# A change to a kernel

A Trainium2 kernel in raw Bass. Each change is traced through the code before it is run; then its result is given, and at the end why.

## The inputs

From the reference program:

~~~python
D_MODEL = 1024
BATCH = 1
SEQ = 512
DEPTH = 1
MEM_LEN = 256
FOX_HEADS = 8
FOX_HEAD_DIM = 64
DSA_HEADS = 8
DSA_HEAD_DIM = 64
IDX_HEADS = 8
IDX_DIM = 64
MEM_HEADS = 4
MEM_HEAD_DIM = 128
BRANCH_WIDTH = 512
N_BRANCHES = 3
D_FF = 2816
ROPE_THETA = 10000.0
Q_BLOCK = 128
TOPK_MAX = 256
EPS = 1e-6
SPLIT_SIZES = (
    BRANCH_WIDTH, BRANCH_WIDTH, BRANCH_WIDTH,
    FOX_HEADS,
    BRANCH_WIDTH, DSA_HEAD_DIM, DSA_HEAD_DIM,
    IDX_HEADS * IDX_DIM, IDX_DIM, IDX_HEADS,
    BRANCH_WIDTH,
    N_BRANCHES * D_MODEL,
)
SPLIT_POINTS = tuple(int(v) for v in np.cumsum(SPLIT_SIZES)[:-1])
D_IN = int(sum(SPLIT_SIZES))
D_MIX = D_MODEL
C_CONV = D_MIX // 2
C_POOL = D_MIX - C_CONV
CONV_HEADS = 8
CONV_WIDTH = 31
POOL_WINDOWS = (2, 4, 8, 16)
N_POOL_GROUPS = len(POOL_WINDOWS)
POOL_GROUP = C_POOL // N_POOL_GROUPS
D_IN_2 = 2 * C_CONV + C_POOL
D_FF_2 = ((8 * D_MODEL // 3 + 255) // 256) * 256
RMS_EPS = 1e-6
LN_EPS = 1e-5
_drawn_inputs = setup_inputs
def setup_inputs(seed=0):
    out = dict(first_inputs(seed))
    for name, value in second_inputs(seed + 1).items():
        if name != "x":
            out[name + "_2"] = value
    return out
def setup_inputs(seed=0):
    import zlib
    import numpy as np
    out = dict(_drawn_inputs(seed))
    spreads = {}
    factors = {'ffn1_norm': 4.72,
     'mix_norm': 4.511,
     'mem_norm': 8.0,
     'fox_q_norm': 8.0,
     'fox_k_norm': 8.0,
     'dsa_q_norm': 8.0,
     'dsa_k_norm': 8.0,
     'mem_q_norm': 8.0,
     'mem_k_norm': 8.0,
     'ffn2_norm': 6.614,
     'b_in_2': 38.186,
     'b_dw_2': 20.163,
     'ln_g_2': 84.683,
     'ln_b_2': 200.0,
     'g_mix_2': 8.0,
     's_pool_2': 8.0,
     'g_ffn_2': 8.0}
    for name, (base, spread) in spreads.items():
        noise = np.random.default_rng([zlib.crc32(name.encode()), seed]).standard_normal(out[name].shape)
        drawn = base * np.exp(spread * noise) if base else spread * noise
        out[name] = __import__('jax').numpy.asarray(drawn.astype(out[name].dtype))
    for name, factor in factors.items():
        out[name] = (out[name] * factor).astype(out[name].dtype)
    return out
~~~

## The kernel

This version passes the check below. Parts that the changes do not touch are left out, as marked.

~~~python
from contextlib import ExitStack
import numpy as np
import concourse.bass as bass
from concourse import mybir
ALU = mybir.AluOpType
ACT = mybir.ActivationFunctionType
F32 = mybir.dt.float32
F32R = mybir.dt.float32r
I32 = mybir.dt.int32
P = 128
D = 1024
S = 512
MEM = 256
DK = D // P
BW = 512
BK = BW // P
HEADS = 8
HD = 64
# ... lines 19 to 23 left out
TAPS = 31
# ... lines 25 to 28 left out
MASKED = -1.0e30
TAKEN = -3.0e38
TURN_RAD = float(2 * np.pi)
TURN_PARTS = (6.28125, 0.0019378662109375, -2.562999725341797e-06, 3.968374517882012e-09)
ROUNDER = 1.5 * 2.0 ** 23
# ... lines 34 to 39 stand in the diff
N_GU, N_DN, N_IN, N_BR, N_WO, N_IN2, N_WO2 = 2 * FC, FC, len(IN_STEPS) + GATES, 12, 8, 12, 8
U_GU1 = 0
U_DN1 = U_GU1 + N_GU
U_IN = U_DN1 + N_DN
U_BR = U_IN + N_IN
# ... lines 45 to 64 left out
NV = sum(n for _, n in VEC_COLS.values())
# ... lines 66 to 71 left out
ITEMS = ([("idx", h, q, (q + 1) * P) for q in range(1, QB) for h in range(HEADS)]
# ... lines 73 to 95 left out
def build(nc, T):
    ctx = ExitStack()
    with ctx:
# ... lines 99 to 106 left out
        raw = at("raw_weights", [P, RING, DK * P], F32)
        wl = at("weights_low", [P, RING, DK * P], F32R, raw_at)
        wh = at("weights_high", [P, RING, DK * P], F32R)
        h = at("residual", [P, DK, S], F32)
        x_at = base[0]
        xh = at("input_high", [P, DK, S], F32R)
        xl = at("input_low", [P, DK, S], F32R)
# ... lines 114 to 148 left out
        vec = at("vectors", [P, NV], F32)
        ident = at("identity", [P, P], F32)
        ones = at("ones", [P, P], F32)
        bd = at("ones_by_head", [P, P], F32)
        cmask = at("causal_mask", [P, S], F32)
# ... lines 154 to 158 left out
        km = at("mem_k", [P, 4, MEM], F32)
# ... lines 160 to 169 left out
        tiles = [at(f"tile{i}", [P, S], F32) for i in range(9)]
        ident_r = at("identity_rounded", [P, P], F32R)
        mask_r = at("causal_mask_rounded", [P, P], F32R, big + 28 * K2 + 1536)
        assert base[0] <= 229368, base[0]
        def v(name, c=0):
            o = VEC_COLS[name][0] + c
            return vec[:, o:o + 1]
# ... lines 177 to 194 left out
        bank = [ctx.enter_context(nc.psum_tensor(f"bank{i}", [P, S], F32)) for i in range(8)]
        sems = {}
        def sem(name):
            if name not in sems:
                sems[name] = ctx.enter_context(nc.semaphore(name))
            return sems[name]
        raw_loaded = [sem(f"raw_loaded{i}") for i in range(RING)]
        high_done, low_done, unit_done = sem("high_done"), sem("low_done"), sem("unit_done")
        t_in, sq_in, halves = [tiles[i] for i in (0, 1, 2, 5)], tiles[3:5], tiles[6:8]
        soft, probs_t, cum = [*tiles[2:5], tiles[8]], tiles[5:7], tiles[8]
        fbias = [tiles[0], tiles[1], cos, sin]
        score_banks = bank[2:5]
        proj = [bank[0], bank[1], bank[7]]
        pooled = tiles[4:8]
        ln_sq = [tiles[0][:, :], tiles[1][:, :], tiles[2][:, :], tiles[3][:, :]]
        tap_sums, conv_bank, maps = {0: bank[2], 1: bank[4]}, bank[6], [bank[5], bank[4]]
        NORM = ("fq", "fk", "dk", "dq", "mq", "km")
        ROPE = ("iq", "ik", "dq", "dk")
        TURN = ("fv", "vm", "ik", "dk")
        INPUTS = ("ffn1", "mix", "ffn2", "mix2", "ffn3", "final")
        NORMS = ("ffn1", "mix", "mem", "ffn2", "mix2", "ln", "ffn3", "final")
        def fed(name, m):
            return INPUTS.index(name) * DK + m + 1
# ... lines 218 to 224 stand in the diff
            return sum(k in kinds for k in steps[:j + 1])
        def chunk_of(steps, j):
            return steps[:j].count(steps[j])
        def tokens(kind):
            return MEM if kind in ("km", "vm") else S
        def heads(kind):
            return 1 if kind in ("mq", "km") else 2
# ... lines 232 to 240 left out
        def chunk_parts(c):
            return (och[:, c - 8, :], ocl[:, c - 8, :]) if c >= 8 else (xh[:, c, :], xl[:, c, :])
# ... lines 243 to 249 left out
        POOL_SQUARES = 5
        MEM_STEP = 0
        SEARCH0 = HEADS // 2
        def gate_unit(g):
            return U_IN + len(IN_STEPS) + g
        def gates_at(n):
            return [g for g in range(GATES) if GATE_STEP[g] + 1 == n]
        def stacked_part(c, b, s):
            return stacked[s * BLOCK:(s + 1) * BLOCK, STACK * (c - 1) + b, TAPS - s:TAPS - s + S]
        def glu_part(c, b):
            return glu[b * BLOCK:(b + 1) * BLOCK, c, TAPS - 1:]
# ... lines 261 to 277 stand in the diff
                    for s in range(RING):
                        sp.wait_ge(unit_done, i * RING + (s - RING + 1))
                        sp.dma_start(raw[:, s, :], T["weights"][bass.ds(i * RING + s, 1)].rearrange("a p n -> p (a n)")
                                     ).then_inc(raw_loaded[s], 16)
            weights(1, U_IN2 // RING)
            for u in range(U_IN2 // RING * RING, U_WO2 // RING * RING + 2 * RING):
                sp.wait_ge(unit_done, u - RING + 1)
                sp.dma_start(raw[:, u % RING, :], T["weights"][u]).then_inc(raw_loaded[u % RING], 16)
                for c in STACKED:
                    if u == U_IN2 + 2 * c + 6:
                        sp.wait_ge(sem("glu_done"), c + 1)
                        for b in range(STACK // 2):
                            for s in range(STACK):
                                sp.dma_start(stacked_part(c, b, s), glu_part(c, b)).then_inc(sem(f"stacked_low{c}"), 16)
            weights(U_WO2 // RING + 2, UNITS // RING)
            for m in range(DK):
                sp.wait_ge(sem("out_ready"), m + 1)
                sp.dma_start(T["out_t"][:, m, :], out_t[:, m, :]).then_inc(sem("out_stored"), 16)
            sp.wait_ge(sem("out_stored"), 16 * DK)
        @block.gpsimd
        def _(pool):
            def low_part(u, i=None):
                pool.wait_ge(high_done, u + 1 if i is None else i * RING + (u + 1))
                pool.tensor_tensor(wl[:, u % RING, :], raw[:, u % RING, :], wh[:, u % RING, :].bitcast(F32),
                                   ALU.subtract).then_inc(low_done, 1)
            def low_parts(first, end):
                start, stop = -(-first // RING), end // RING
                for u in range(first, start * RING):
                    low_part(u)
                with pool.Fori(start, stop) as i:
                    for s in range(RING):
                        low_part(s, i)
                for u in range(stop * RING, end):
                    low_part(u)
            added_up = [0]
            def add_square(total, square):
                pool.tensor_tensor(total, total, square, ALU.add).then_inc(sem("squares_added"), 1)
                added_up[0] += 1
                pool.wait_ge(sem("squares_added"), added_up[0])
            def add_squares(name):
# ... lines 318 to 327 stand in the diff
                m = j - MEM_STEP - 4
                if 1 <= m < DK:
                    pool.wait_ge(sem("mem_square"), m + 1)
                    add_square(mem_in[:, 0, :], mem_in[:, m, :])
                i = j - 2
                if IN_STEPS[i] in NORM:
                    k, n = upto_step(IN_STEPS, NORM, i), tokens(IN_STEPS[i])
                    pool.wait_ge(sem("in_square_high"), k)
                    pool.tensor_tensor(sq_low[k % 2][:, 0:n], sq_in[k % 2][:, 0:n], sq_high[k % 2][:, 0:n].bitcast(F32),
                                       ALU.subtract).then_inc(sem("in_square_low"), 1)
            for g in range(GATES):
                low_part(gate_unit(g) + 2)
                pool.wait_ge(sem("gates_out"), g + 1)
                pool.tensor_tensor(gate_slot(g), gate_slot(g), rstd[:, :], ALU.mult).then_inc(sem("gates_scaled"), 1)
            low_parts(U_BR + 2, U_GU2 + 2)
            add_squares("ffn2")
            low_parts(U_GU2 + 2, U_IN2 + 2)
            add_squares("mix2")
            low_parts(U_IN2 + 2, U_GU3 + 2)
            add_squares("ffn3")
            low_parts(U_GU3 + 2, UNITS)
            add_squares("final")
        @block.tensor
        def _(pe):
            def products(out, u, k, rh, rl, start, stop):
                w = slice(k * P, (k + 1) * P)
# ... lines 354 to 364 stand in the diff
                    if first and m == held[0]:
                        pe.wait_ge(sem(held[1]), held[2])
                    mm = products(bank[m][:, :], u, m, rh, rl, bool(first), False)
                mm.then_inc(unit_done, 1)
            def spread_last(name, u, first, second):
                pe.wait_ge(low_done, u + 2)
                for m in range(DK):
                    mm = products(bank[m][:, :], u, m, *first, False, False)
                    if m == DK - 1:
                        mm.then_inc(unit_done, 1)
                    mm = products(bank[m][:, :], u + 1, m, *second, False, True)
                    mm.then_inc(sem(f"{name}_gathered") if m < DK - 1 else unit_done, 1)
            def pair_start(name, u0, out0, out1):
                for k in range(DK + 3):
# ... lines 379 to 386 stand in the diff
                                pe.wait_ge(sem("residual_added"), added(name, 1))
# ... lines 388 to 398 stand in the diff
                mm.then_inc(sem("norm_sum"), 1)
            def spread_factor(name):
                pe.wait_ge(sem("norm_inverse"), nth(name))
                for b in range(QB):
                    mm = pe.matmul(bank[5][:, b * P:(b + 1) * P], root[:, 1, b:b + 1].to_broadcast([P, P]),
                                   ident[:, :], start=True, stop=True)
# ... lines 405 to 413 stand in the diff
                        for g in range(2):
                            project(u0 + 2 * c + g, bank[2 * c + g][:, :], xh, xl, i * 4 + (u0 + 2 * c + g + 1))
            def down(name, feed, u0):
                pe.wait_ge(sem(f"{feed}_factor"), 1)
                pe.wait_ge(sem(f"{name}_split"), 3)
                for f in range(2):
                    spread_unit(u0 + f, hh[:, f, :], hl[:, f, :], u0 + f + 1, first=(4, 5, 6, 7, 0, 1, 2, 3) if f == 0 else (), held=(0, f"{name}_banks", FC))
                pe.wait_ge(sem(f"{name}_split"), FC)
                with pe.Fori(0, (FC - 6) // 4) as i:
                    for c in range(4):
                        f = bass.ds(i * 4 + (c + 2), 1)
                        spread_unit(u0 + 2 + c, hh[:, f, :].rearrange("p a n -> p (a n)"),
                                    hl[:, f, :].rearrange("p a n -> p (a n)"), i * 4 + (u0 + c + 3))
                pe.wait_ge(sem(f"{name}_split"), FC + 1)
                for f in range(FC - 4, FC - 2):
                    spread_unit(u0 + f, hh[:, f, :], hl[:, f, :], u0 + f + 1)
                spread_last(name, u0 + FC - 2, (hh[:, FC - 2, :], hl[:, FC - 2, :]), (hh[:, FC - 1, :], hl[:, FC - 1, :]))
            def stepped(fill):
                n_steps = len(IN_STEPS)
                for j in range(2, n_steps + FLUSH):
                    if j == 2:
                        pair_start("mix", U_IN, proj[0][:, :], proj[1][:, :])
                    if j < n_steps:
# ... lines 437 to 443 left out
                        rh, rl = (mem_h, mem_l) if n == MEM else (xh, xl)
# ... lines 445 to 481 left out
                    if j == MEM_STEP + 11:
                        pe.wait_ge(sem("squares_added"), squares("mix") + DK - 1)
                        for b in range(MEM // P):
                            mm = pe.matmul(bank[6][:, b:b + 1], mem_in[:, 0, b * P:(b + 1) * P], ones[:, 0:1],
                                           start=True, stop=True)
                        mm.then_inc(sem("norm_sum"), 1)
                    if j == MEM_STEP + 12:
                        pe.wait_ge(sem("norm_inverse"), nth("mem"))
                        for b in range(MEM // P):
# ... lines 491 to 496 stand in the diff
                for g in range(GATES):
                    u = gate_unit(g)
                    if g == 0:
                        pe.wait_ge(sem("in_taken"), len(IN_STEPS))
                    for k in range(DK):
                        for part in range(3):
                            if k == 0 and part == 0:
                                pe.wait_ge(low_done, u + 1)
                                if g >= 2:
                                    pe.wait_ge(sem("gates_out"), g - 1)
                            w = slice(k * P, (k + 1) * P)
                            mm = pe.matmul(bank[g % 2][:, :], (wl if part == 1 else wh)[:, u % RING, w],
                                           (xl if part == 2 else xh)[:, k, :],
                                           start=(k == 0 and part == 0), stop=(k == DK - 1 and part == 2))
                            if k == DK - 1 and part == 2:
                                mm.then_inc(unit_done, 1)
                            elif g == GATES - 1 and part == 2:
# ... lines 514 to 530 left out
            def scores(p):
                kind, _, _, ext = ITEMS[2 * p]
# ... lines 533 to 539 left out
                for part in range(parts):
                    for n in (2 * p, 2 * p + 1):
                        left, right = score_operands(n)
                        cols = slice(part * size, part * size + size)
# ... lines 544 to 591 left out
            def branch(m, n):
# ... lines 593 to 596 left out
                for k in range(BK):
                    b = (m * 3 + n) * BK + k
                    if b % DK == 0:
                        pe.wait_ge(low_done, U_BR + b // DK + 1)
                    if m == 0:
                        pe.wait_ge(sem("out_split"), n * BK + k + 1)
                    rh, rl, o = ((xh, xl, 0), (xh, xl, 4), (och, ocl, 0))[n]
                    mm = products(bank[3 * (m % 2) + n][:, :], U_BR + b // DK, b % DK,
                                  rh[:, o + k, :], rl[:, o + k, :], k == 0, k == BK - 1)
                    if b % DK == DK - 1:
                        mm.then_inc(unit_done, 1)
# ... lines 608 to 672 left out
            def pool_half(first, end):
                for b in range(first, end):
                    u, (k, m) = U_WO2 + b // DK, POOL_HALF[b]
                    if b % DK == 0:
                        pe.wait_ge(low_done, u + 1)
# ... lines 678 to 684 left out
                    if b % DK == DK - 1:
                        mm.then_inc(unit_done, 1)
# ... lines 687 to 721 left out
            gate_up("g3", "ffn3", U_GU3)
            down("g3", "ffn3", U_DN3)
            pe.wait_ge(sem("residual_added"), added("final", 4))
            sums("final")
            pe.wait_ge(sem("residual_added"), added("final", 5))
            spread_factor("final")
        @block.scalar
        def _(act):
            def high(u, i=None):
                wait, trip = (lambda c: c) if i is None else (lambda c: i * 4 + c), u // RING + 1
                act.wait_ge(raw_loaded[u % RING], 16 * trip if i is None else i * 16 + 16 * trip)
                if u >= RING or i is not None:
                    act.wait_ge(unit_done, wait(u - RING + 1))
                act.copy(wh[:, u % RING, :], raw[:, u % RING, :]).then_inc(high_done, 1)
# ... lines 736 to 745 stand in the diff
                               ).then_inc(sem("norm_root"), 1)
            def feed(name, gain, u_last):
                after(u_last)
                for m in range(DK):
                    act.wait_ge(sem("residual_added"), added(name, m))
                    feed_chunk(name, gain, m)
            def take_gates(n, cast=True):
                for g in gates_at(n):
                    if cast:
                        after(gate_unit(g))
                    act.wait_ge(unit_done, gate_unit(g) + 1)
                    act.copy(gate_slot(g), bank[g % 2][:, :]).then_inc(sem("gates_out"), 1)
            def stepped():
                n_steps = len(IN_STEPS)
                for j in range(n_steps + FLUSH):
                    take_gates(j - n_steps - FLUSH)
                    if j < n_steps:
                        after(U_IN + j)
# ... lines 764 to 775 left out
                    if 0 <= i < n_steps and IN_STEPS[i] in NORM:
# ... lines 777 to 779 left out
                        act.activation(norm_banks[k % 2][:, 0:n], norm_banks[k % 2][:, 0:n], ACT.Sqrt, bias=eps[:, 0:1],
                                       scale=float(heads(kind)) / P).then_inc(sem("in_rooted"), 1)
                    if j == 2:
# ... lines 783 to 785 left out
                        act.activation(forget[:, 1], forget[:, 1], ACT.Exp, scale=-1.0).then_inc(sem("act_own"), 1)
# ... lines 787 to 801 left out
                    if 0 <= i < n_steps and IN_STEPS[i] in ROPE:
# ... lines 803 to 809 left out
                        for to in range(0, HD if kind in ("dk", "ik") else P, half):
                            of = to + (half if to % HD == 0 else -half)
                            mm = act.copy(halves[k % 2][to:to + half, :], t_in[i % 4][of:of + half, :])
                        mm.then_inc(sem("in_rotated"), 1)
                    if j == 7:
                        act.wait_ge(sem("forget_out"), 1)
                        act.dma_start(T["forget_sums"], cum[0:HEADS, :]).then_inc(sem("forget_stored"), 16)
                    for t, step in ((ki, 0), (kd, IN_STEPS.index("dk"))):
                        if j == step + 4:
                            act.wait_ge(sem("in_roped"), upto_step(IN_STEPS, ROPE, step))
                            act.dma_start(t[HD:P, :], t[0:HD, :]).then_inc(sem("shared_keys"), 16)
# ... lines 821 to 834 stand in the diff
                        act.copy(hh[:, f, :].rearrange("p a n -> p (a n)"), tiles[2 + c][:, :]
                                 ).then_inc(sem(f"{name}_high"), 1)
                pair(None)
                with act.Fori(1, FC // 2) as i:
                    pair(i)
            def rotary_tables():
# ... lines 841 to 844 left out
                act.activation(cos[:, :], turns[:, :], ACT.Sin, bias=eps[:, 2:3], scale=-1.0
                               ).then_inc(sem("sine"), 1)
            def down(u0, loads=(), between=None):
                for f in range(2):
                    after(u0 + f)
                if between:
                    between()
                with act.Fori(0, (FC - 6) // 4) as i:
                    for c in range(4):
                        after(u0 + 2 + c, i)
                for f in range(FC - 4, FC - 2):
                    after(u0 + f)
# ... lines 857 to 871 stand in the diff
            feed("mix", "mix_norm", U_IN - 1)
            stepped()
            def bias(hd):
                act.dma_start(fbias[hd % 4][:, :], T["forget_sums"][hd, :].partition_broadcast(P)
# ... lines 876 to 882 left out
            def take_turned(p):
                for n in (2 * (p - TURN_LAG), 2 * (p - TURN_LAG) + 1):
# ... lines 885 to 888 left out
                    act.copy(probs_t[s % 2][:, 0:ext], bank[5 + s % 2][:, 0:ext]).then_inc(sem("turned_out"), 1)
            for p in range(LAST):
# ... lines 891 to 910 left out
                if ends_chunk(p - WEIGH_LAG):
                    c = chunk_id(2 * (p - WEIGH_LAG))
                    act.wait_ge(sem("weighed"), 2 * (p - WEIGH_LAG - IDX_PAIRS) + 2)
                    act.copy(chunk_home(c), heads_bank[:, :]).then_inc(sem("heads_out"), 1)
# ... lines 915 to 922 left out
                for c in SPLITS.get(p, ()):
# ... lines 924 to 926 left out
                    elif c == DK - 1:
                        act.wait_ge(unit_done, U_BR)
                    else:
                        act.wait_ge(sem("out_split"), 8)
                    act.copy(chunk_parts(c)[0], chunk_home(c)).then_inc(sem("out_high"), 1)
# ... lines 932 to 943 left out
            for u in range(U_BR, U_BR + N_BR):
                if u >= U_BR + 2:
                    after(u)
                for m in range(DK):
                    if U_BR + (12 * m + 11) // DK == u:
                        act.wait_ge(sem("merge_summed"), m + 1)
                        act.copy(mgh[:, m, :], tiles[3 + m % 2][:, :]).then_inc(sem("merged_high"), 1)
# ... lines 951 to 972 left out
            def map_high(i):
                g = WINDOW_OF[i]
                act.wait_ge(sem("pool_out"), i + 1)
                act.copy(wo2_high[:, 4 + g, :], ymix_pool[:, g, :]).then_inc(sem("mixed_high"), 1)
# ... lines 977 to 1002 left out
            for c in range(4):
                act.wait_ge(sem("centred"), c + 1)
                act.activation(ln_sq[c], conv[:, c, :], ACT.Square).then_inc(sem("ln_square"), 1)
# ... lines 1006 to 1010 left out
            for c in range(4):
# ... lines 1012 to 1014 left out
                act.copy(wo2_high[:, c, :], ymix[:, c, :]).then_inc(sem("mixed_high"), 1)
# ... lines 1016 to 1025 left out
        def _(dve):
# ... lines 1027 to 1031 left out
            def low(name, gain, m):
                dve.wait_ge(sem("input_high"), fed(name, m))
                dve.scalar_tensor_tensor(out=xl[:, m, :], in0=h[:, m, :], scalar=v(gain, m),
                                         in1=xh[:, m, :].bitcast(F32), op0=ALU.mult, op1=ALU.subtract
                                         ).then_inc(sem("input_low"), 1)
# ... lines 1037 to 1039 left out
            def total_squares(name):
                for i, m in enumerate((*range(POOL_SQUARES + 1, DK), 0)):
                    if m:
                        dve.wait_ge(sem("input_square"), fed(name, m))
                    else:
                        dve.wait_ge(sem("squares_added"), squares(name))
# ... lines 1046 to 1054 stand in the diff
                dve.wait_ge(sem(f"{name}_factor"), 1)
            def feed(name, gain, gathered, u_last, share, parts=True):
                for m in range(DK):
                    if m < DK - 1:
                        dve.wait_ge(sem(f"{gathered}_gathered"), m + 1)
                    else:
                        dve.wait_ge(unit_done, u_last + 1)
                    dve.scalar_tensor_tensor(out=h[:, m, :], in0=bank[m][:, :], scalar=share,
                                             in1=h[:, m, :], op0=ALU.mult, op1=ALU.add
                                             ).then_inc(sem("residual_added"), 1)
                    if parts and m:
                        low(name, gain, m - 1)
                if parts:
                    low(name, gain, DK - 1)
            def gate_up(name, u0):
                dve.sem_inc(sem(f"{name}_split"), 1)
                with dve.Fori(0, FC // 2) as i:
                    for c in range(2):
                        one = i * 2 + (c + 1)
                        dve.wait_ge(unit_done, i * 4 + (u0 + 2 * c + 1))
                        dve.tensor_tensor(tiles[c][:, :], bank[2 * c][:, :], rstd[:, :], ALU.mult
                                          ).then_inc(sem(f"{name}_gate"), 1)
                        dve.wait_ge(unit_done, i * 4 + (u0 + 2 * c + 2))
                        dve.wait_ge(sem(f"{name}_split"), one)
                        dve.tensor_tensor(tiles[2 + c][:, :], bank[2 * c + 1][:, :], rstd[:, :], ALU.mult
                                          ).then_inc(sem(f"{name}_banks"), 1)
                        dve.wait_ge(sem(f"{name}_silu"), one)
                        dve.wait_ge(sem(f"{name}_banks"), one)
                        dve.tensor_tensor(tiles[2 + c][:, :], tiles[2 + c][:, :], tiles[c][:, :], ALU.mult
                                          ).then_inc(sem(f"{name}_act"), 1)
                        dve.wait_ge(sem(f"{name}_high"), one)
                        f = bass.ds(i * 2 + c, 1)
                        dve.tensor_tensor(hl[:, f, :].rearrange("p a n -> p (a n)"), tiles[2 + c][:, :],
                                          hh[:, f, :].rearrange("p a n -> p (a n)").bitcast(F32), ALU.subtract
                                          ).then_inc(sem(f"{name}_split"), 1)
            def stepped():
                n_steps = len(IN_STEPS)
                for j in range(n_steps + FLUSH):
                    if j - MEM_STEP == 12:
                        inverse("mem", MEM // P)
                    if j < n_steps:
# ... lines 1096 to 1101 left out
                        dve.wait_ge(unit_done, U_IN + j + 1)
# ... lines 1103 to 1106 left out
                    if 0 <= i < n_steps and IN_STEPS[i] in TURN:
# ... lines 1108 to 1110 left out
                        src = bank[4 + k % 2][:, 0:n].rearrange("p (b f) -> p b f", f=P)
                        if kind in ("fv", "vm"):
                            dst = fv if kind == "fv" else vm
                            dve.tensor_copy(dst[:, :, c * P:(c + 1) * P], src).then_inc(sem("in_turned_out"), 1)
                        elif kind == "dk":
                            dve.tensor_copy(dv[:, :, :], src[:, :, 0:HD]).then_inc(sem("in_turned_out"), 1)
# ... lines 1117 to 1125 left out
                    if 0 <= i < n_steps and IN_STEPS[i] in NORM:
# ... lines 1127 to 1130 left out
                        gain = ({"f": "fox_", "d": "dsa_", "m": "mem_", "k": "mem_"}[kind[0]]
# ... lines 1132 to 1138 left out
                    if i >= 0 and IN_STEPS[i] in ROPE:
# ... lines 1140 to 1146 left out
                        dve.tensor_tensor(out, t, halves[k % 2][0:m, :], ALU.add).then_inc(sem("in_roped"), 1)
# ... lines 1148 to 1154 left out
                    if j == 2:
                        dve.wait_ge(sem("forget_ln"), 1)
                        dve.scalar_tensor_tensor(out=forget[:, 0].rearrange("p b h -> p (b h)"),
                                                 in0=forget[:, 0].rearrange("p b h -> p (b h)"), scalar=0.0,
                                                 in1=forget[:, 1].rearrange("p b h -> p (b h)"),
                                                 op0=ALU.min, op1=ALU.subtract).then_inc(sem("forget_logs"), 1)
# ... lines 1161 to 1164 left out
                    if 0 <= m < DK:
                        dve.wait_ge(sem("mem_high"), m + 1)
                        dve.scalar_tensor_tensor(out=mem_l[:, m, :], in0=mem_in[:, m, :], scalar=v("mem_norm", m),
                                                 in1=mem_h[:, m, :].bitcast(F32), op0=ALU.mult, op1=ALU.subtract
                                                 ).then_inc(sem("mem_low"), 1)
                    if m == 12:
# ... lines 1171 to 1187 stand in the diff
            own(dve.tensor_scalar(turns_raw[:, :], ang[:, :], 1.0 / TURN_RAD, ROUNDER, ALU.mult, ALU.add))
            own(dve.tensor_scalar(turns[:, :], turns_raw[:, :], -ROUNDER, None, ALU.add))
            for part in TURN_PARTS:
                own(dve.scalar_tensor_tensor(out=ang[:, :], in0=turns[:, :], scalar=-part, in1=ang[:, :],
                                             op0=ALU.mult, op1=ALU.add))
# ... lines 1193 to 1195 left out
            for to in range(0, P, HD):
                half = slice(to, to + HD // 2)
                dve.tensor_scalar(sin[half, :], sin[half, :], -1.0, None, ALU.mult).then_inc(sem("sine_signed"), 1)
            feed("mix", "mix_norm", "g1", U_IN - 1, 0.5)
            factor("mix")
            dve.wait_ge(sem("sine_signed"), P // HD)
            dve.tensor_copy(bd_r[:, :], bd[:, :]).then_inc(sem("ones_rounded"), 1)
            dve.tensor_copy(ones_r[:, :], ones[:, :]).then_inc(sem("ones_rounded"), 1)
# ... lines 1204 to 1212 left out
            def shift(n):
                kind, hd, q, ext = ITEMS[n]
                s, c = n - N_IDX, n % 4
                if kind == "fox":
                    add = fbias[hd % 4][:, 0:ext]
                    dve.wait_ge(sem(f"bias_loaded{hd % 4}"), 16 * (hd // 4 + 1))
                elif kind == "dsa":
                    add = kept(q) if q else cmask[:, S - P:S]
                else:
                    add = cmask[:, 0:ext]
# ... lines 1223 to 1225 left out
                dve.tensor_tensor_reduce(soft[n % 4][:, 0:ext], score_banks[n % 3][:, 0:ext], add, -1.0, 3.0e38,
                                         ALU.add, ALU.min, stat[:, 0, c:c + 1]).then_inc(sem("shifted"), 1)
# ... lines 1228 to 1236 left out
            dve.tensor_copy(mask_r[:, :], cmask[:, S - P:S]).then_inc(sem("mask_rounded"), 1)
            pending = []
            for p in range(LAST + 1):
                for n in (2 * p, 2 * p + 1):
                    if n < N_IDX:
                        kind, hd, q, ext = ITEMS[n]
                        dve.wait_ge(sem("relu_done"), n + 1)
                        dve.scalar_tensor_tensor(out=kept(q), in0=soft[n % 4][:, 0:ext], scalar=iw[:, q, hd:hd + 1],
                                                 in1=kept(q) if hd else cmask[:, S - ext:S],
                                                 op0=ALU.mult, op1=ALU.add).then_inc(sem("idx_added"), 1)
# ... lines 1247 to 1265 left out
            for m in range(DK):
                dve.wait_ge(sem("gate_ready"), 3 * (m + 1))
                if m % 2:
                    dve.wait_ge(unit_done, U_BR + (12 * m + 11) // DK + 1)
# ... lines 1270 to 1285 left out
            dve.wait_ge(unit_done, U_DN2 + 18)
# ... lines 1287 to 1303 left out
            def windows(i):
# ... lines 1305 to 1308 left out
                src, shift_by, k = pool_in[:, g, :], 1, 0
                while shift_by < width:
                    dst = (psum_a, psum_b)[k % 2]
                    own(dve.tensor_tensor(dst[:, PADW:], src[:, PADW:], src[:, PADW - shift_by:PADW - shift_by + S],
                                          ALU.add))
                    src, shift_by, k = dst, shift_by * 2, k + 1
# ... lines 1315 to 1321 left out
            def taps():
                for c, count in DVE_TAPS.items():
                    for k in range(count):
                        w, src, total = v("w_dw_2", c * TAPS + k), glu[:, c, k:k + S], tap_sums[c][:, :]
# ... lines 1326 to 1335 left out
            def merge():
                dve.wait_ge(sem("taps_summed"), 2)
                dve.wait_ge(sem("taps_gathered"), 1)
                dve.tensor_tensor(conv[:, 1, :], conv[:, 1, :], conv_bank[:, :], ALU.add).then_inc(sem("taps_merged"), 1)
# ... lines 1340 to 1345 left out
            for j, kind in enumerate(IN2_STEPS):
                c = chunk_of(IN2_STEPS, j)
                out = {"a": tiles[c % 2][:, :], "s": sig[:, c % 2, :], "p": pool_in[:, c, PADW:]}[kind]
                dve.wait_ge(unit_done, U_IN2 + j + 1)
                dve.tensor_tensor(out, proj[j % 3][:, :], rstd[:, :], ALU.mult).then_inc(sem("in2_taken"), 1)
                if kind == "s":
# ... lines 1352 to 1356 left out
                    dve.scalar_tensor_tensor(out=glu[:, c, TAPS - 1:], in0=tiles[c % 2][:, :],
                                             scalar=v("b_in_2", c), in1=sig[:, c % 2, :],
                                             op0=ALU.add, op1=ALU.mult).then_inc(sem("glu_done"), 1)
# ... lines 1360 to 1373 left out
            def add_ln_square(c):
                dve.wait_ge(sem("ln_square"), c + 1)
                dve.tensor_tensor(ln_sq[0], ln_sq[0], ln_sq[c], ALU.add).then_inc(sem("ln_squares_added"), 1)
# ... lines 1377 to 1420 left out
def in_units(w, w_mem):
# ... lines 1422 to 1424 left out
    cols = {"ik": np.concatenate([ik, ff, iw, pad], axis=1), "dk": np.concatenate([dk, dv], axis=1),
# ... lines 1426 to 1438 left out
def vectors(a):
# ... lines 1440 to 1463 left out
def constants():
    i = np.arange(P)
    ident = np.eye(P, dtype=np.float32)
# ... lines 1467 to 1473 left out
def kernel(**inputs):
# ... lines 1475 to 1494 left out
    T = {n: nc.dram_tensor(n, x.shape, mybir.dt.from_np(x.dtype), kind="ExternalInput").ap()
         for n, x in arrays.items()}
    T["out_t"] = nc.dram_tensor("out_t", (P, DK, S), F32, kind="ExternalOutput").ap()
    T["forget_sums"] = nc.dram_tensor("forget_sums", (HEADS, S), F32, kind="Internal").ap()
# ... lines 1499 to 1502 left out
~~~

## The check

Each version is built for the chip and then run in the instruction-level simulator with its race detector on. The run must end, and the outputs must be finite and agree with the reference within bounds. A version can fail by a data race, a semaphore race, a deadlock, NaN or inf, wrong values, a read of memory that it has not written, or a refusal by the build. The simulator fills memory that was never written with NaN and refuses most reads of bytes that still belong to an earlier tile.

## Change 1, to the kernel above

~~~diff
--- before.py
+++ after.py
@@ -34,6 +34,11 @@
 PI_BELOW = 3.1415925
 RING = 4
 LEAD = 2
+FIRST = ((0, slice(0, 2 * P)), (0, slice(2 * P, 4 * P)), (1, slice(0, 4 * P)), (0, slice(4 * P, 8 * P)),
+         (1, slice(4 * P, 8 * P)))
+FIRST_AT = (0, 2, 3, 4, 6)
+DVE_LOWS = 4
+WARM = 7
 IN_STEPS = (["ik"] + ["fq"] * 4 + ["fk"] * 4 + ["iq", "mq", "iq", "dq"] + ["fv", "km", "vm", "dq"] * 3
             + ["fv", "km", "vm", "dk", "mq", "iq", "mq", "mq", "iq"])
 GATES = 3 * DK
@@ -218,7 +223,9 @@
         def added(name, m):
             return fed(name, m) - DK
         def squares(name):
-            return (INPUTS.index(name) + 1) * (POOL_SQUARES - 1) + (DK - 1) * (name not in ("ffn1", "mix"))
+            return INPUTS.index(name) * (POOL_SQUARES - 1) + (DK - 1) * (name != "mix")
+        def totalled(name):
+            return DK - 1 + INPUTS.index(name) * (DK - POOL_SQUARES)
         def nth(name):
             return NORMS.index(name) + 1
         def upto_step(steps, kinds, j):
@@ -261,17 +268,31 @@
         block = ctx.enter_context(nc.Block())
         @block.sync
         def _(sp):
-            sp.dma_start(raw[:, 0, :], T["weights"][0]).then_inc(raw_loaded[0], 16)
-            sp.dma_start(vec[:, :], T["vectors"]).then_inc(sem("vectors_loaded"), 16)
-            for c in range(4):
-                sp.dma_start(h[:, 2 * c:2 * c + 2, :], T["x_t"][:, 2 * c:2 * c + 2, :]).then_inc(sem(f"x_loaded{c}"), 16)
-                if c == 0:
-                    sp.dma_start(raw[:, 1, :], T["weights"][1]).then_inc(raw_loaded[1], 16)
-            for dst, src in ((ident, "identity"), (ones, "ones"), (bd, "ones_by_head"),
-                             (cmask, "causal_mask")):
+            def first_x(m):
+                sp.dma_start(h[:, m, :], T["x_t"][:, m, :]).then_inc(sem(f"x_loaded{m}"), 16)
+            def constant(dst, src):
                 sp.dma_start(dst[:, :], T[src]).then_inc(sem("constants_loaded"), 16)
-            for u in range(2, RING):
-                sp.dma_start(raw[:, u, :], T["weights"][u]).then_inc(raw_loaded[u], 16)
+            def first_weights(part):
+                u, cols = FIRST[part]
+                sp.dma_start(raw[:, u, cols], T["weights"][u, :, cols]
+                             ).then_inc(raw_loaded[u] if part >= 3 else sem(f"first_raw{part}"), 16)
+            first_weights(0)
+            first_x(0)
+            first_weights(1)
+            first_x(2)
+            first_weights(2)
+            first_weights(3)
+            first_x(4)
+            first_weights(4)
+            for m in range(5, DK):
+                first_x(m)
+            sp.dma_start(raw[:, 2, :], T["weights"][2]).then_inc(raw_loaded[2], 16)
+            sp.dma_start(vec[:, DK:], T["vectors"][:, DK:]).then_inc(sem("vectors_loaded"), 16)
+            constant(ident, "identity")
+            constant(ones, "ones")
+            sp.dma_start(raw[:, 3, :], T["weights"][3]).then_inc(raw_loaded[3], 16)
+            constant(bd, "ones_by_head")
+            constant(cmask, "causal_mask")
             sp.dma_start(pos[:, :], T["positions"]).then_inc(sem("positions_loaded"), 16)
             def weights(first, end):
                 with sp.Fori(first, end) as i:
@@ -318,10 +339,10 @@
                 for m in range(1, POOL_SQUARES):
                     pool.wait_ge(sem("input_square"), fed(name, m))
                     add_square(tiles[0][:, :], tiles[m][:, :])
-            low_part(0)
-            low_part(1)
-            add_squares("ffn1")
-            low_parts(2, U_IN + 2)
+            pool.wait_ge(sem("first_low"), len(FIRST) + DVE_LOWS - 2)
+            pool.sem_inc(low_done, DVE_LOWS)
+            pool.wait_ge(sem("squares_totalled"), DK - 1)
+            low_parts(DVE_LOWS, U_IN + 2)
             add_squares("mix")
             for j in range(2, len(IN_STEPS) + 2):
                 low_part(U_IN + j)
@@ -354,11 +375,14 @@
                 pe.matmul(out, wh[:, u % RING, w], rh, start=start, stop=False)
                 pe.matmul(out, wl[:, u % RING, w], rh, start=False, stop=False)
                 return pe.matmul(out, wh[:, u % RING, w], rl, start=False, stop=stop)
-            def project(u, out, rh, rl, low_at, n=S):
-                pe.wait_ge(low_done, low_at)
+            def project(u, out, rh, rl, low_at, n=S, inside=None, behind=None, low=low_done):
+                pe.wait_ge(low, low_at)
                 for k in range(DK):
                     mm = products(out, u, k, rh[:, k, 0:n], rl[:, k, 0:n], k == 0, k == DK - 1)
-                mm.then_inc(unit_done, 1)
+                    if k == DK - 1:
+                        mm.then_inc(unit_done, 1)
+                    if k == behind:
+                        inside()
             def spread_unit(u, rh, rl, low_at, first=(), held=(None,)):
                 pe.wait_ge(low_done, low_at)
                 for m in first or range(DK):
@@ -379,8 +403,13 @@
                     for unit, out, c in ((u0, out0, k), (u0 + 1, out1, k - 3)):
                         if not 0 <= c < DK:
                             continue
-                        if c == 0:
-                            pe.wait_ge(low_done, unit + 1)
+                        if name != "ffn1":
+                            if c == 0:
+                                pe.wait_ge(low_done, unit + 1)
+                        else:
+                            for part, (of, cols) in enumerate(FIRST):
+                                if of == unit and cols.start == c * P:
+                                    pe.wait_ge(sem("first_low"), part + 1)
                         if unit == u0:
                             pe.wait_ge(sem("input_low"), fed(name, c))
                             if c == 0 and name != "ffn1":
@@ -388,11 +417,12 @@
                         mm = products(out, unit, c, xh[:, c, :], xl[:, c, :], c == 0, c == DK - 1)
                         if c == DK - 1:
                             mm.then_inc(unit_done, 1)
-                sums(name)
+                if name != "ffn1":
+                    sums(name)
             def sums(name):
                 if name == "ffn1":
                     pe.wait_ge(sem("constants_loaded"), 16 * 4)
-                pe.wait_ge(sem("squares_totalled"), (INPUTS.index(name) + 1) * (DK - POOL_SQUARES))
+                pe.wait_ge(sem("squares_totalled"), totalled(name))
                 for b in range(QB):
                     mm = pe.matmul(bank[4][:, b:b + 1], tiles[0][:, b * P:(b + 1) * P], ones[:, 0:1],
                                    start=True, stop=True)
@@ -405,9 +435,15 @@
                 mm.then_inc(sem("norm_spread"), 1)
             def gate_up(name, feed, u0):
                 pair_start(feed, u0, bank[0][:, :], bank[1][:, :])
-                spread_factor(feed)
-                project(u0 + 2, bank[2][:, :], xh, xl, u0 + 3)
-                project(u0 + 3, bank[3][:, :], xh, xl, u0 + 4)
+                if feed == "ffn1":
+                    project(u0 + 2, bank[2][:, :], xh, xl, len(FIRST) + 1, inside=lambda: sums(feed), behind=DK - 1,
+                            low=sem("first_low"))
+                    project(u0 + 3, bank[3][:, :], xh, xl, len(FIRST) + 2, inside=lambda: spread_factor(feed), behind=2,
+                            low=sem("first_low"))
+                else:
+                    spread_factor(feed)
+                    project(u0 + 2, bank[2][:, :], xh, xl, u0 + 3)
+                    project(u0 + 3, bank[3][:, :], xh, xl, u0 + 4)
                 with pe.Fori(1, FC // 2) as i:
                     for c in range(2):
                         pe.wait_ge(sem(f"{name}_banks"), i * 2 + (c - 1))
@@ -491,6 +527,9 @@
                             mm = pe.matmul(bank[6][:, b * P:(b + 1) * P], root[:, 1, b:b + 1].to_broadcast([P, P]),
                                            ident[:, :], start=True, stop=True)
                         mm.then_inc(sem("norm_spread"), 1)
+            pe.wait_ge(sem("zeroed"), 1)
+            for _ in range(WARM):
+                pe.matmul(bank[7][:, 0:MEM], km[:, 0, 0:P], km[:, 0, :], start=True, stop=True)
             gate_up("g1", "ffn1", U_GU1)
             down("g1", "ffn1", U_DN1)
             def gate_products():
@@ -736,10 +775,14 @@
             def after(u, i=None):
                 if u + LEAD < UNITS:
                     high(u + LEAD, i=i)
+            def feed_high(gain, m):
+                act.activation(xh[:, m, :], h[:, m, :], ACT.Copy, scale=v(gain, m)).then_inc(sem("input_high"), 1)
+            def feed_square(m):
+                act.activation(tiles[m][:, :], h[:, m, :], ACT.Square).then_inc(sem("input_square"), 1)
             def feed_chunk(name, gain, m):
                 if gain:
-                    act.activation(xh[:, m, :], h[:, m, :], ACT.Copy, scale=v(gain, m)).then_inc(sem("input_high"), 1)
-                act.activation(tiles[m][:, :], h[:, m, :], ACT.Square).then_inc(sem("input_square"), 1)
+                    feed_high(gain, m)
+                feed_square(m)
             def feed_root(name, src, n=QB, count=D, bias=0):
                 act.wait_ge(sem("norm_sum"), nth(name))
                 act.activation(root[:, 0, 0:n], src[:, 0:n], ACT.Sqrt, bias=eps[:, bias:bias + 1], scale=1.0 / count
@@ -821,14 +864,16 @@
             def gate_up(name, feed_name, u0):
                 def pair(i):
                     for c in range(2):
-                        after(u0 + 2 * c, i)
+                        if u0 or i is not None:
+                            after(u0 + 2 * c, i)
                         if c == 0 and i is None:
                             feed_root(feed_name, bank[4])
-                            after(u0 + 1)
+                            if u0:
+                                after(u0 + 1)
                         one = (0 if i is None else i * 2) + (c + 1)
                         act.wait_ge(sem(f"{name}_gate"), one)
                         act.activation(tiles[c][:, :], tiles[c][:, :], ACT.Silu).then_inc(sem(f"{name}_silu"), 1)
-                        if c or i is not None:
+                        if i is not None or (u0 and c):
                             after(u0 + 2 * c + 1, i)
                         act.wait_ge(sem(f"{name}_act"), one)
                         f = bass.ds(i * 2 + c, 1) if i is not None else slice(c, c + 1)
@@ -857,15 +902,28 @@
                 for dst, src, name in loads:
                     act.dma_start(dst, T[src]).then_inc(sem(name), 16)
                 after(u0 + FC - 2)
-            high(0)
+            act.dma_start(vec[:, 0:DK], T["vectors"][:, 0:DK]).then_inc(sem("gains_loaded"), 16)
+            for m in (1, 3):
+                act.dma_start(h[:, m, :], T["x_t"][:, m, :]).then_inc(sem(f"x_loaded{m}"), 16)
+            for m in range(DK):
+                if m in FIRST_AT:
+                    part = FIRST_AT.index(m)
+                    u, cols = FIRST[part]
+                    act.wait_ge(raw_loaded[u] if part >= 3 else sem(f"first_raw{part}"), 16)
+                    act.copy(wh[:, u, cols], raw[:, u, cols]).then_inc(high_done if part >= 3 else sem("first_high"), 1)
+                if m == 0:
+                    act.wait_ge(sem("gains_loaded"), 16)
+                act.wait_ge(sem(f"x_loaded{m}"), 16)
+                feed_high("ffn1_norm", m)
+            high(2)
+            act.wait_ge(sem("eps_set"), 4)
             act.wait_ge(sem("vectors_loaded"), 16)
             for m in range(DK):
-                if m % 2 == 0:
-                    act.wait_ge(sem(f"x_loaded{m // 2}"), 16)
-                feed_chunk("ffn1", "ffn1_norm", m)
-                if m == 1:
-                    high(1)
-            act.wait_ge(sem("eps_set"), 4)
+                if m == 5:
+                    high(3)
+                feed_square(m)
+            high(4)
+            high(5)
             gate_up("g1", "ffn1", U_GU1)
             down(U_DN1, ((mem_in[:, :, :], "mem_t", "mem_loaded"), (tri[:, :], "triangle", "triangle_loaded")),
                  rotary_tables)
@@ -1046,9 +1104,21 @@
                     total = tiles[POOL_SQUARES] if m else tiles[0]
                     dve.tensor_tensor(total[:, :], tiles[POOL_SQUARES][:, :], tiles[m][:, :], ALU.add
                                       ).then_inc(sem("squares_totalled"), 1)
-                    dve.wait_ge(sem("squares_totalled"), INPUTS.index(name) * (DK - POOL_SQUARES) + i + 1)
+                    dve.wait_ge(sem("squares_totalled"), totalled(name) - (DK - POOL_SQUARES) + i + 1)
+            def total_first_squares():
+                for m in range(1, DK):
+                    dve.wait_ge(sem("input_square"), fed("ffn1", m))
+                    if m == 5:
+                        dve.wait_ge(high_done, 4)
+                        first_low(3, slice(0, DK * P))
+                    dve.tensor_tensor(tiles[0][:, :], tiles[0][:, :], tiles[m][:, :], ALU.add
+                                      ).then_inc(sem("squares_totalled"), 1)
+                    dve.wait_ge(sem("squares_totalled"), m)
             def factor(name):
-                total_squares(name)
+                if name == "ffn1":
+                    total_first_squares()
+                else:
+                    total_squares(name)
                 inverse(name)
                 dve.wait_ge(sem("norm_spread"), nth(name))
                 dve.tensor_copy(rstd[:, :], bank[5][:, :]).then_inc(sem(f"{name}_factor"), 1)
@@ -1171,17 +1241,32 @@
                         dve.wait_ge(sem("norm_spread"), nth("mem"))
                         dve.tensor_copy(mem_rstd[:, :], bank[6][:, 0:MEM]).then_inc(sem("mem_factor"), 1)
                         dve.wait_ge(sem("mem_factor"), 1)
+            dve.memset(km[:, 0, :], 0.0).then_inc(sem("zeroed"), 1)
             for c, val in enumerate((EPS, LN_EPS, float(np.pi / 2), 1.0)):
                 dve.memset(eps[:, c:c + 1], val).then_inc(sem("eps_set"), 1)
+            def first_low(u, cols):
+                dve.tensor_tensor(wl[:, u, cols], raw[:, u, cols], wh[:, u, cols].bitcast(F32), ALU.subtract
+                                  ).then_inc(sem("first_low"), 1)
+            for m in range(DK):
+                if m in FIRST_AT:
+                    part = FIRST_AT.index(m)
+                    if part >= 3:
+                        dve.wait_ge(high_done, part - 2)
+                    else:
+                        dve.wait_ge(sem("first_high"), part + 1)
+                    first_low(*FIRST[part])
+                if m == 0:
+                    dve.wait_ge(sem("gains_loaded"), 16)
+                low("ffn1", "ffn1_norm", m)
+            dve.wait_ge(high_done, 3)
+            first_low(2, slice(0, DK * P))
+            factor("ffn1")
+            gate_up("g1", U_GU1)
+            dve.wait_ge(sem("constants_loaded"), 16 * 4)
+            dve.tensor_copy(ident_r[:, :], ident[:, :])
             dve.wait_ge(sem("vectors_loaded"), 16)
             for name, scale in (("fox_q_norm", HD ** -0.5), ("dsa_q_norm", HD ** -0.5), ("mem_q_norm", P ** -0.5)):
                 own(dve.tensor_scalar(v(name), v(name), scale, None, ALU.mult))
-            for m in range(DK):
-                low("ffn1", "ffn1_norm", m)
-            dve.wait_ge(sem("constants_loaded"), 16 * 4)
-            dve.tensor_copy(ident_r[:, :], ident[:, :])
-            factor("ffn1")
-            gate_up("g1", U_GU1)
             dve.wait_ge(sem("positions_loaded"), 16)
             own(dve.tensor_copy(turns[:, :], pos[:, :]))
             own(dve.tensor_scalar(ang[:, :], turns[:, :], v("inv_freq"), None, ALU.mult))
~~~

### Trace

1. Hunks in order.
- Constants `FIRST`, `FIRST_AT`, `DVE_LOWS`, `WARM`: five column parts of units 0 and 1.
- `squares` changed and `totalled` added: counts for `squares_added` and `squares_totalled`.
- sync: units 0 and 1 load in parts, on `first_raw0..2` and `raw_loaded[0..1]`; x loads per chunk, here 0, 2 and 4 to 7, on `x_loaded{m}`; vec loads from column DK on; the four constants are spread out.
- gpsimd: low parts 0 to 3 and the ffn1 adds go; `sem_inc(low_done, 4)` arrives.
- `project` gains `inside`, `behind` and `low`. `pair_start` waits on `first_low` for ffn1.
- `sums` waits for `totalled`; it and `spread_factor` move inside units 2 and 3 for ffn1.
- tensor: seven warm matmuls read `km` and write `bank[7]`.
- scalar: `feed_high` and `feed_square` are split; `gate_up` skips four `after` calls; a new prologue does highs 0 to 5.
- vector: `total_first_squares`, the `km` memset, `first_low`, and moved vector scaling and `ident_r`.

2. Do the pool counts still match? Pool adds per named input are POOL_SQUARES-1 = 4, and ffn1 now adds none. For mix, `squares` gives 1*4 + 0 = 4. Mem adds 7 more, and PE waits for `squares("mix") + DK - 1` = 11. For ffn2 it gives 8 + 7 = 15, against a real 4 + 7 + 4 = 15. These agree.

3. `squares_totalled`: ffn1 increments it seven times, m = 1..7, and `totalled("ffn1")` = 7. Mix goes over m = 6, 7, 0 and waits for 10 - 3 + i + 1 = 8, 9, 10; `totalled("mix")` = 10. The last, final (index 5), ends at 22 = 7 + 15.

4. First weights. Parts 0, 1, 2 have their own `first_raw` semaphores; part 3 gives `raw_loaded[0]` 16 and part 4 gives `raw_loaded[1]` 16. Columns of unit 0: 0:256, 256:512, 512:1024. Unit 1: 0:512, 512:1024. All 1024 columns of each are covered. The next load of slot 0 (unit 4) waits for `unit_done` 1 and brings `raw_loaded[0]` to 32, which `high(4)` expects (16*2).

5. Are high parts and low parts matched? ACT works at m = 0, 2, 3 with `first_high` 1, 2, 3, then at m = 4 and 6 with `high_done` 1 and 2. DVE waits `part + 1` for parts 0..2 and `part - 2` = 1, 2 for parts 3 and 4. `high(2)` makes 3, and DVE waits for 3; `high(3)` makes 4, and DVE waits for 4 at m = 5. `high(4)` and `high(5)` make 5 and 6; Pool's `low_part(0, i=1)` waits for 4 + 1 = 5.

6. wl shares raw's address, so each `first_low` overwrites what it reads. ACT must have copied those columns first, and the semaphores of step 5 fire on that copy's completion. The elementwise in-place form is the one `low_part` already has, on the same kinds of operands; all operands are SBUF starting at partition 0, so the two-quadrant hang the Trainium skill describes for VectorE does not arise.

7. PE reads of wl. Unit 0: c = 0 waits for 1, c = 2 for 2, c = 4 for 4. Unit 1: c = 0 for 3, c = 4 for 5. `project` of unit 2 waits for 6 and unit 3 for 7. DVE issues parts 0..4, unit 2, then unit 3 as the sixth and seventh increments. No read precedes its part. k = 3 is the tight trip: unit 0 c = 3 needs `input_low` 4, and unit 1 c = 0 needs `first_low` 3, done before it at m = 3.

8. Could `low_done` mislead a reader? Pool waits for `first_low` 5 + 4 - 2 = 7, adds 4, and later parts make 5 onward. PE's first wait on it in the loop is 4 + 0 + 1 = 5. Pool is the only engine that increments it.

9. Cycle check. ACT: eight `feed_high`, `high(2)`, waits for eps and vectors, squares 0..4, `high(3)`, squares 5..7, then `high(4)`, which waits for `unit_done` 1. Unit 0 needs only `first_low` 1, 2, 4 and `input_low` 8, all from work before that. `high(5)` needs `unit_done` 2, likewise. PE then runs unit 2 (DVE after `high_done` 3), then `sums` needs 7 totals; DVE's total at m = 5 needs `high_done` 4, issued before square 5 on ACT. `norm_sum` releases `feed_root`, DVE's inverse releases `spread_factor`. PE meets unit 3's `first_low` 7 first, already passed in DVE's m = 5 trip. The chain ends without a cycle.

10. Skipped `after` calls. Before, the first pair did highs 2, 3, 4, 5. With u0 = 0 and i None all four are now skipped and all four are in the prologue. With u0 nonzero, c = 0 and 1 do the old ones. The loop at i = 1 begins with unit 6.

11. Squares. `tiles[0]` is read at m = 1 after `input_square` 2, so squares 0 and 1 are written. The running total is read again only after `wait_ge(squares_totalled, m)`, which matters because VectorE's DRAIN does not make a same-engine read-after-write safe. PE's read of `tiles[0]` precedes DVE's gate write through `norm_sum`, `norm_root` and `norm_spread`.

12. PSUM. Warm matmuls write bank 7 with start=True and nobody reads it; `down` later opens bank 7 with a start on the same engine. `spread_factor` inside unit 3 writes bank 5 while bank 3's group is open; `first_mm` clears only its own bank's bits, so bank 3 keeps its sum. DVE copies bank 5 and ACT reads bank 4 while PE fills bank 3: different banks. `down` waits for the factor before touching 4 and 5.

13. `km[:, 0, :]` is zeroed before the warm matmuls via `zeroed`. Its next write is in `stepped`, behind much later `unit_done` values, and matmuls finish in order. Nothing printed places another buffer on it.

14. x chunks: sync gives 0, 2, 4, 5, 6, 7 and ACT gives 1, 3; ACT waits for each. DVE's `low` reads h behind `input_high`, hence behind the load. Gains: `vec[:, 0:DK]` is loaded on `gains_loaded`, which ACT and DVE both await. This rests on `ffn1_norm` standing first in `VEC_COLS`; those lines are left out.

15. Moved DVE work. Scaling still follows `vectors_loaded`, and its columns are normalisation gains first used in `stepped`. `ident_r` is written after `gate_up` but before all of DVE's mix increments, which PE's `stepped` waits behind; `constants_loaded` 64 precedes it. `eps` is still awaited at 4 before the roots. The order of the three `own` scalings before the rotary ones is unchanged.

16. Forecast: every count and wait closes. The riskiest new access is PE reading the first wl columns, written in place by DVE; `pe.wait_ge(sem("first_low"), part + 1)` closes it. What remains is the unseen column order of the gains. A pass is expected.

Verdict before the run: it passes the check (chance of passing: 87 in 100).

### Result

The version passed the check. It also gave the right result on a Trainium2 chip.

## Why change 1 passed

A near version failed with a semaphore race:

~~~text
SemaphoreRace: Pool (I-338) increments semaphore 105:low_done from 4 to 5 and is not ordered after PE (I-824)'s wait for it >= 3, which can be met by DVE (I-8236) (incremented it to 3) and also by this update: on hardware the wait may pass after either.
~~~

From that version to this one:

~~~diff
--- before.py
+++ after.py
@@ -319,7 +319,4 @@
         def _(pool):
             def low_part(u, i=None):
-                if i is None and u == DVE_LOWS:
-                    pool.wait_ge(low_done, DVE_LOWS)
-                    pool.wait_ge(sem("squares_totalled"), DK - 1)
                 pool.wait_ge(high_done, u + 1 if i is None else i * RING + (u + 1))
                 pool.tensor_tensor(wl[:, u % RING, :], raw[:, u % RING, :], wh[:, u % RING, :].bitcast(F32),
@@ -343,4 +340,7 @@
                     pool.wait_ge(sem("input_square"), fed(name, m))
                     add_square(tiles[0][:, :], tiles[m][:, :])
+            pool.wait_ge(sem("first_low"), len(FIRST) + DVE_LOWS - 2)
+            pool.sem_inc(low_done, DVE_LOWS)
+            pool.wait_ge(sem("squares_totalled"), DK - 1)
             low_parts(DVE_LOWS, U_IN + 2)
             add_squares("mix")
@@ -376,6 +376,6 @@
                 pe.matmul(out, wl[:, u % RING, w], rh, start=False, stop=False)
                 return pe.matmul(out, wh[:, u % RING, w], rl, start=False, stop=stop)
-            def project(u, out, rh, rl, low_at, n=S, inside=None, behind=None):
-                pe.wait_ge(low_done, low_at)
+            def project(u, out, rh, rl, low_at, n=S, inside=None, behind=None, low=low_done):
+                pe.wait_ge(low, low_at)
                 for k in range(DK):
                     mm = products(out, u, k, rh[:, k, 0:n], rl[:, k, 0:n], k == 0, k == DK - 1)
@@ -410,8 +410,5 @@
                             for part, (of, cols) in enumerate(FIRST):
                                 if of == unit and cols.start == c * P:
-                                    if part < 3:
-                                        pe.wait_ge(sem("first_low"), part + 1)
-                                    else:
-                                        pe.wait_ge(low_done, unit + 1)
+                                    pe.wait_ge(sem("first_low"), part + 1)
                         if unit == u0:
                             pe.wait_ge(sem("input_low"), fed(name, c))
@@ -440,6 +437,8 @@
                 pair_start(feed, u0, bank[0][:, :], bank[1][:, :])
                 if feed == "ffn1":
-                    project(u0 + 2, bank[2][:, :], xh, xl, u0 + 3, inside=lambda: sums(feed), behind=DK - 1)
-                    project(u0 + 3, bank[3][:, :], xh, xl, u0 + 4, inside=lambda: spread_factor(feed), behind=2)
+                    project(u0 + 2, bank[2][:, :], xh, xl, len(FIRST) + 1, inside=lambda: sums(feed), behind=DK - 1,
+                            low=sem("first_low"))
+                    project(u0 + 3, bank[3][:, :], xh, xl, len(FIRST) + 2, inside=lambda: spread_factor(feed), behind=2,
+                            low=sem("first_low"))
                 else:
                     spread_factor(feed)
@@ -1112,5 +1111,5 @@
                     if m == 5:
                         dve.wait_ge(high_done, 4)
-                        first_low(3, slice(0, DK * P)).then_inc(low_done, 1)
+                        first_low(3, slice(0, DK * P))
                     dve.tensor_tensor(tiles[0][:, :], tiles[0][:, :], tiles[m][:, :], ALU.add
                                       ).then_inc(sem("squares_totalled"), 1)
@@ -1247,5 +1246,6 @@
                 dve.memset(eps[:, c:c + 1], val).then_inc(sem("eps_set"), 1)
             def first_low(u, cols):
-                return dve.tensor_tensor(wl[:, u, cols], raw[:, u, cols], wh[:, u, cols].bitcast(F32), ALU.subtract)
+                dve.tensor_tensor(wl[:, u, cols], raw[:, u, cols], wh[:, u, cols].bitcast(F32), ALU.subtract
+                                  ).then_inc(sem("first_low"), 1)
             for m in range(DK):
                 if m in FIRST_AT:
@@ -1253,13 +1253,12 @@
                     if part >= 3:
                         dve.wait_ge(high_done, part - 2)
-                        first_low(*FIRST[part]).then_inc(low_done, 1)
                     else:
                         dve.wait_ge(sem("first_high"), part + 1)
-                        first_low(*FIRST[part]).then_inc(sem("first_low"), 1)
+                    first_low(*FIRST[part])
                 if m == 0:
                     dve.wait_ge(sem("gains_loaded"), 16)
                 low("ffn1", "ffn1_norm", m)
             dve.wait_ge(high_done, 3)
-            first_low(2, slice(0, DK * P)).then_inc(low_done, 1)
+            first_low(2, slice(0, DK * P))
             factor("ffn1")
             gate_up("g1", U_GU1)
~~~

The place most easily broken is the handover of `low_done`. Units 0 to 3 get their low parts on DVE, later units on Pool. In the near version both engines incremented `low_done`. PE's wait for unit 2, `u0 + 3` = 3, was meant for DVE's third increment, but Pool's increment from 4 to 5 was ordered neither after that wait nor after that third increment. The guard `if i is None and u == DVE_LOWS` never holds there: `low_parts(4, ...)` starts with its `Fori` loop at i = 1, so Pool's `pool.wait_ge(low_done, DVE_LOWS)` and its wait for seven totals are not issued. Pool's first subtraction waits only for `high_done` 5, and `high(4)` needs only `unit_done` 1, which PE reaches before its wait for unit 2. Had they been issued, those two waits would have ordered Pool behind the DVE increments that PE's wait counts, which is enough. The message names exactly this: Pool's update, PE's wait for `>= 3`, DVE's increment to 3.

This version separates the counters. DVE alone raises `first_low`, and for the low parts of ffn1's units 0 to 3 PE waits only on it: `part + 1` for the five parts, then `len(FIRST) + 1` = 6 and `len(FIRST) + 2` = 7 through `low=sem("first_low")`. Pool alone raises `low_done`. After `first_low` reaches 7, `pool.sem_inc(low_done, DVE_LOWS)` gives 4, and the next subtraction gives 5. PE's first wait on `low_done` is 4 + 0 + 1 = 5. No printed wait on either counter can be met by increments from two engines. The rule comes from the message; the single-writer layout comes from the code.

The trace in hindsight. The forecast was right. Step 8 decided it: Pool waits for `first_low` 7, adds 4, is the only engine that increments `low_done`, and PE first waits there for 5. Step 7 supplies the other half, the `first_low` waits up to 7. Step 14 rested on the unseen column order of `VEC_COLS`, and step 13 on unseen allocation lines for `km`; the simulator pass and the right result on the chip settle both doubts for this version. The final step ranked the in-place `wl` read as riskiest, while the near run broke at the counter that step 8 had already closed.

To carry over. When a change moves the first few of one engine's counted increments to another engine, check each wait on that counter against both engines' increments. Where such a wait is a `>=` wait and does not count an increment of 1 by the second incrementer, that increment must be ordered behind the third engine's wait or behind the increments that this wait counts; either is enough.
